# A change to a kernel

A Trainium2 kernel in Tile. Each change is traced through the code before it is run; then its result is given, and at the end why.

## The inputs

From the reference program:

~~~python
D_MODEL = 1024
BATCH = 1
SEQ = 1024
DEPTH = 1
D_MIX = D_MODEL
D_FOX = D_MIX // 2
D_RET = D_MIX - D_FOX
FOX_HEADS = 8
FOX_HEAD_DIM = D_FOX // FOX_HEADS
RET_HEADS = 4
RET_HEAD_DIM = D_RET // RET_HEADS
D_FF = 2816
BLOCK_Q = 128
RET_CHUNK = 128
ROPE_BASE = 10000.0
LN_EPS = 1e-5
N_MOD = 9
DEEPNORM_ALPHA = (2.0 * DEPTH) ** 0.25
DEEPNORM_BETA = (8.0 * DEPTH) ** -0.25
FFN_RES_WEIGHT = 0.5
SPLITS = [D_FOX, 2 * D_FOX, 3 * D_FOX, 3 * D_FOX + FOX_HEADS,
          3 * D_FOX + FOX_HEADS + D_RET, 3 * D_FOX + FOX_HEADS + 2 * D_RET,
          3 * D_FOX + FOX_HEADS + 3 * D_RET]
D_IN_PROJ = 3 * D_FOX + FOX_HEADS + 4 * D_RET
kernel_name = "fox_retnet_hymba_macaron_deepnorm_adaln"
_first_inputs = setup_inputs
_narrow_inputs = setup_inputs
~~~

The reference program's inputs, by name, type and shape:

~~~text
x: float32 [1, 1024, 1024]
c: float32 [1, 1024]
w_ada: float32 [1, 1024, 9216]
b_ada: float32 [1, 9216]
ffn1_w_gate: float32 [1, 1024, 2816]
ffn1_w_up: float32 [1, 1024, 2816]
ffn1_w_down: float32 [1, 2816, 1024]
ln1_g: float32 [1, 1024]
ln1_b: float32 [1, 1024]
w_in: float32 [1, 1024, 3592]
fox_b_f: float32 [1, 8]
ret_gn_g: float32 [1, 512]
ret_gn_b: float32 [1, 512]
w_o: float32 [1, 1024, 1024]
ln2_g: float32 [1, 1024]
ln2_b: float32 [1, 1024]
ffn2_w_gate: float32 [1, 1024, 2816]
ffn2_w_up: float32 [1, 1024, 2816]
ffn2_w_down: float32 [1, 2816, 1024]
ln3_g: float32 [1, 1024]
ln3_b: float32 [1, 1024]
~~~

## The kernel

This version passes the check below. Parts that the changes do not touch are left out, as marked.

~~~python
from contextlib import ExitStack
import numpy as np
import concourse.bass as bass
import concourse.tile as tile
from concourse import mybir
from concourse.masks import make_identity
from concourse._compat import with_exitstack
F32 = mybir.dt.float32
F32R = mybir.dt.float32r
BF16 = mybir.dt.bfloat16
AF = mybir.ActivationFunctionType
ALU = mybir.AluOpType
AX = mybir.AxisListType
P = 128
D = 1024
S = 1024
KT = D // P
TT = S // P
DFF = 2816
NF = DFF // P
FB = 3
ALPHA = 2.0 ** 0.25
EPS = 1e-5
FOX_H, FOX_D = 8, 64
RET_H, RET_D = 4, 128
C_FQ, C_FK, C_FV, C_FL = 0, 512, 1024, 1536
# ... lines 27 to 34 stand in the diff
    ang = (np.arange(S, dtype=np.float32)[:, None] * inv[None, :]).astype(np.float32)
    cos = np.cos(ang.astype(np.float64)).astype(np.float32).T
    sin = np.sin(ang.astype(np.float64)).astype(np.float32).T
    cosT = np.concatenate([cos, cos], axis=0)
    sinT = np.concatenate([-sin, sin], axis=0)
    lg = np.log1p(-np.power(2.0, -5.0 - np.arange(RET_H)))
    idx = np.arange(P, dtype=np.float64)
    dT = np.where(idx[None, :] >= idx[:, None], 1.0, 0.0)[:, None, :] * np.exp(-lg[None, :] * (idx[:, None] + 1.0))[:, :, None]
# ... lines 43 to 45 left out
    tri = np.where(idx[None, :] >= idx[:, None], 1.0, 0.0)
    tabs = {"cosT": cosT, "sinT": sinT, "dT": dT, "qdec": qdec, "kdec": kdec, "tri": tri}
    return {n: np.ascontiguousarray(a.astype(np.float32)) for n, a in tabs.items()}, [float(np.float32(v)) for v in cdec]
@with_exitstack
def layer(ctx, tc, t, out, cdec):
    nc = tc.nc
    V, A, G, T, Q = nc.vector, nc.scalar, nc.gpsimd, nc.tensor, nc.sync
    cp = ctx.enter_context(tc.tile_pool(name="cp", bufs=1))
    mp = ctx.enter_context(tc.tile_pool(name="mp", bufs=1))
    dp = ctx.enter_context(tc.tile_pool(name="dp", bufs=1, space=bass.MemoryType.DRAM))
    psum = {}
    def open_psum(stack, name, **banks):
        psum["pool"] = stack.enter_context(tc.tile_pool(name=name, bufs=1, space=bass.MemoryType.PSUM))
        psum["banks"] = banks
    def f32(x):
        return x.bitcast(F32)
    def bank(tag):
        return psum["pool"].tile([P, 512], F32, tag=tag, name="ps_" + tag, bufs=psum["banks"][tag])
    def slot(tag, bufs, shape, dtype):
        return mp.tile(shape, dtype, tag=tag, name=tag, bufs=bufs)
    def hslot():
        return slot("hT", 16, [P, 2, 512], F32R)
    def accslot(shape=(P, 1024)):
        return slot("acc", 8, list(shape), F32)
    def rawslot(shape):
        return slot("raw", 2, shape, F32)
    def wslot(shape):
        return slot("w", 6, shape, F32R)
    def rowslot(shape=(P, 1024), dtype=F32):
        return slot("row", 2, list(shape), dtype)
    def gateslot():
        return slot("gate", 2, [P, 1024], F32)
    def tmpslot(dtype=F32):
        return slot("tmp", 2, [P, 512], dtype)
# ... lines 80 to 87 stand in the diff
    Q.dma_start(rows, t["b_ada"].rearrange("o (k p) -> (o k) p", p=P))
    ident = cp.tile([P, P], F32, name="ident")
    make_identity(nc, ident)
    ident_b = cp.tile([P, P], BF16, name="ident_b")
    V.tensor_copy(ident_b, ident)
    cmask = cp.tile([P, P], BF16, name="cmask")
    G.memset(cmask, 0.0)
    G.affine_select(out=cmask, in_=cmask, compare_op=ALU.is_ge, fill=NEG, base=0,
                    pattern=[[-1, P]], channel_multiplier=1)
    ones = cp.tile([P, P], F32, name="ones")
    V.memset(ones, 1.0)
    ones_r = cp.tile([P, P], F32R, name="ones_r")
    V.tensor_copy(ones_r, ones)
    neghalf = cp.tile([P, 8], F32, name="neghalf")
    V.memset(neghalf, -0.5)
    pt = bank("o")
# ... lines 104 to 107 left out
    pt = bank("o")
# ... lines 109 to 113 left out
    def load_ln_cols():
        names = ("ln1_g", "ln1_b", "ln2_g", "ln2_b")
        r = slot("tmp", 2, [32, P], F32)
        for i, nm in enumerate(names):
            Q.dma_start(r[8 * i:8 * i + 8, :], t[nm].rearrange("o (k p) -> (o k) p", p=P))
        pt = bank("t")
# ... lines 120 to 124 left out
    mods = {}
    def mod_psum(v, wide=None):
        acc = rowslot()
        for k in range(KT):
            yield
            for h in range(1 if wide else 2):
                hs = slice(h * 512, (h + 1) * 512) if not wide else slice(0, 1024)
                raw = wide() if wide else tmpslot()
                Q.dma_start(raw, w_ada[k * P:(k + 1) * P, v * D + hs.start:v * D + hs.stop])
                if k == 0:
                    V.tensor_scalar(acc[:, hs], raw, cact[:, 0:1], None, ALU.mult)
                else:
                    V.scalar_tensor_tensor(acc[:, hs], raw, cact[:, k:k + 1], acc[:, hs], ALU.mult, ALU.add)
        yield
        ah, al = wslot([P, 1024]), wslot([P, 1024])
        split(ah, al, acc)
        yield
        pms = []
        for h in range(2):
            hs = slice(h * 512, (h + 1) * 512)
            pm = bank("a")
            T.matmul(pm, ones_r, ah[:, hs], start=True, stop=False)
            T.matmul(pm, ones_r, al[:, hs], start=False, stop=True)
            pms.append(pm)
        return pms
    def mod_row(v, scale, key, wide=None):
        pms = yield from mod_psum(v, wide)
        br = rowslot()
        Q.dma_start(br, t["b_ada"][0, v * D:(v + 1) * D].partition_broadcast(P))
        gb = gateslot()
        for h, pm in enumerate(pms):
            hs = slice(h * 512, (h + 1) * 512)
            V.tensor_tensor(gb[:, hs], pm, br[:, hs], ALU.add)
# ... lines 158 to 163 stand in the diff
            pms = yield from mod_psum(v)
            row = rowslot()
            for h, pm in enumerate(pms):
                A.copy(row[0:1, h * 512:(h + 1) * 512], pm[0:1, :])
            Q.dma_start(r16[8 * i:8 * i + 8, :], row[0:1, :].rearrange("o (k p) -> o k p", p=P))
        pt = bank("o")
        T.transpose(pt[:, :16], r16, ident[:16, :16])
        sc = cp.tile([P, 8], F32, name=f"sc{vsc}")
        a = cp.tile([P, 8], F32, name=f"a{vsc}")
        b = cp.tile([P, 8], F32, name=f"b{vsc}")
        V.scalar_tensor_tensor(sc, pt[:, 0:8], 1.0, bcol(vsc), ALU.add, ALU.add)
        V.tensor_tensor(b, pt[:, 8:16], bcol(vsh), ALU.add)
        V.tensor_tensor(a, ln_cols[gname], sc, ALU.mult)
        V.tensor_tensor(sc, ln_cols[bname], sc, ALU.mult)
        V.tensor_tensor(b, b, sc, ALU.add)
        mods[key] = (a, b)
    def mod_stream(*gens):
        for g in gens:
            yield from g
    def step(stream, n, until=None):
# ... lines 184 to 196 stand in the diff
        raw = rawslot([P, nk, n])
        c = 0
        for s in srcs:
            w = s.shape[1]
            Q.dma_start(raw[:, :, c:c + w], s[k0 * P:(k0 + nk) * P, :].rearrange("(k p) c -> p k c", p=P))
            c += w
        wh, wl = wslot([P, nk, n]), wslot([P, nk, n])
        split(wh, wl, raw, eng)
        return wh, wl
    def proj_mm(pb, w, hk, k):
        wh, wl = w
        T.matmul(pb, wh[:, k, :], hk[:, 0, :], start=k == 0, stop=False)
        T.matmul(pb, wh[:, k, :], hk[:, 1, :], start=False, stop=False)
        T.matmul(pb, wl[:, k, :], hk[:, 0, :], start=False, stop=k == KT - 1)
    def proj_T(hT, w, hf):
        pb = bank("a")
        for k in range(KT):
            proj_mm(pb, w, hT[k][hf], k)
        return pb
    def steps_T(hT, w, hf):
        pb = bank("a")
        for k in range(KT):
            proj_mm(pb, w, hT[k][hf], k)
            yield
        return pb
    def steps_rows(hT, ws, tt, n):
        hf, c0 = tt // 4, (tt % 4) * P
        pv = bank("a")
        for k in range(KT):
            wh, wl = (w[:, k % 4, :] for w in ws[k // 4])
            hh = hT[k][hf][:, 0, c0:c0 + P]
            hl = hT[k][hf][:, 1, c0:c0 + P]
            T.matmul(pv[:, :n], hh, wh, start=k == 0, stop=False)
            T.matmul(pv[:, :n], hh, wl, start=False, stop=False)
            T.matmul(pv[:, :n], hl, wh, start=False, stop=k == KT - 1)
            yield
        return pv
    def run(gen):
        while True:
            try:
                next(gen)
            except StopIteration as e:
                return e.value
    def row_bcast(name, scale):
        r = rowslot()
        Q.dma_start(r, t[name][0].partition_broadcast(P))
        if scale != 1.0:
            A.mul(r, r, scale)
        return r
    def stats(x):
        st = cp.tile([P, 2, 6], F32, tag="st", name="st", bufs=4)
        for h in range(2):
            V.bn_stats(st[:, h, :], x[:, h * 512:(h + 1) * 512])
        mv = cp.tile([P, 2], F32, tag="mv", name="mv", bufs=4)
        V.bn_aggr(mv, st)
# ... lines 252 to 258 stand in the diff
        V.tensor_scalar(x, x, mv[:, 0:1], rs, ALU.subtract, ALU.mult)
    def affine_rows(x, gr, br):
        G.tensor_tensor(x, x, gr, ALU.mult)
# ... lines 262 to 271 stand in the diff
            raw = rawslot([P, 1024])
            Q.dma_start(raw, wd[j * P:(j + 1) * P, :])
            G.tensor_tensor(raw, raw, mods[gate], ALU.mult)
            wh = fp.tile([P, 1024], F32R, tag="wd", name="wd", bufs=8)
            wl = fp.tile([P, 1024], F32R, tag="wd", name="wd", bufs=8)
            split(wh, wl, raw)
            return wh, wl
        for bi, blk in enumerate(BLOCKS):
            fs, wds = [], []
            for j in blk:
                pre = first.get(j, [None, None])
                w = [load_w([m[:, j * P:(j + 1) * P]]) if p is None else None for m, p in zip((wg, wu), pre)]
                if after is not None:
                    after(j, 0)
                fj = []
                for hf in range(2):
                    if hf == 1 and bi == 0 and j == blk[-1]:
                        if after is not None:
                            after(j, 1)
                        wds = [load_down(i) for i in blk]
                    pg, pu = (p[hf] if p is not None else proj_T(hT, m, hf) for m, p in zip(w, pre))
# ... lines 293 to 298 stand in the diff
                fs.append(fj)
                if bi > 0:
# ... lines 301 to 306 stand in the diff
                    fh = fs[i][hf][:, 0, c0:c0 + P]
                    fl = fs[i][hf][:, 1, c0:c0 + P]
                    wh, wl = wds[i]
                    st, sp = i == 0, i == len(blk) - 1
                    for dh in range(2):
                        dsl = slice(dh * 512, (dh + 1) * 512)
                        T.matmul(pb[dh], fh, wh[:, dsl], start=st, stop=False)
                        T.matmul(pb[dh], fh, wl[:, dsl], start=False, stop=False)
                    for dh in range(2):
                        dsl = slice(dh * 512, (dh + 1) * 512)
# ... lines 317 to 323 stand in the diff
    b1 = cp.tile([P, 8], F32, name="b1")
    x = t["x"][0]
# ... lines 326 to 331 stand in the diff
        wg, wu, wd = t["ffn1_w_gate"][0], t["ffn1_w_up"][0], t["ffn1_w_down"][0]
        pgu = {0: [[bank("a"), bank("a")], [bank("s"), bank("s")]], 1: [[bank("s"), bank("o")], None]}
        for _ in range(WARM):
            T.matmul(pgu[1][0][1][:, :P], ident_b, ident_b, start=True, stop=True)
        for j in range(KT):
            js = slice(j * P, (j + 1) * P)
            xr = fp.tile([P, 8, P], F32, tag="f", name="xr", bufs=8)
            Q.dma_start(xr, x[:, js].rearrange("(t p) c -> p t c", p=P))
            pm = bank("t")
            for i, (v, dst, extra) in enumerate(((0, b1, 0.0), (1, a1, 1.0))):
                wa = fp.tile([P, 8, P], F32, tag="wd" if v == 1 or j % 2 else "f", name="wa", bufs=8)
                last_dma = Q.dma_start(wa, w_ada[:, v * D + j * P:v * D + (j + 1) * P].rearrange("(k p) c -> p k c", p=P))
                if v == 0:
                    G.tensor_tensor(wa, wa, cact.unsqueeze(2).broadcast_to([P, 8, P]), ALU.mult)
# ... lines 346 to 358 left out
            if j == 0:
                ws0 = [load_w([wg[:, 0:P]]), load_w([wu[:, 0:P]])]
            elif j == 1:
                ws0.append(load_w([wg[:, P:2 * P]]))
            for hf in range(2):
                hT1[j][hf] = hslot()
                last_op = to_hT([xr[:, 4 * hf + i, :] for i in range(4)], a1[:, j:j + 1], b1[:, j:j + 1], hT1[j][hf])
            for tt in range(TT):
                A.mul(acc[tt][:, js], xr[:, tt, :], ALPHA)
            for hf in range(2):
                for w, pb in zip(ws0, (pgu[0][0], pgu[0][1], pgu[1][0])):
                    if j == 1 and w is ws0[2]:
                        proj_mm(pb[hf], w, hT1[0][hf], 0)
# ... lines 372 to 405 stand in the diff
        n = 264 if grp == 1 else 256
        c0 = C_FV + grp * 256
        ws = [load_w([w_in[:, c0:c0 + n]], nk=4, k0=4 * i, eng=G if grp == 0 else V) for i in range(2)]
        for tt in range(TT):
            pv = yield from steps_rows(hT2, ws, tt, n)
            vt[grp, tt] = [vp.tile([P, 2, 64], F32R, tag="v", name="v", bufs=32) for _ in range(4)]
            for i, v in enumerate(vt[grp, tt]):
                hi, lo = v[:, i % 2, :], v[:, 1 - i % 2, :]
                A.copy(hi, pv[:, i * 64:(i + 1) * 64])
# ... lines 415 to 423 stand in the diff
        cosT = rp.tile([P, S], F32, name="cosT")
        sinT = rp.tile([P, S], F32, name="sinT")
        def rotary(pb, hf, dst, scale):
            hs = slice(hf * 512, (hf + 1) * 512)
            sw = tmpslot()
            A.activation(sw[0:64, :], pb[64:128, :], AF.Copy, scale=scale)
            A.activation(sw[64:128, :], pb[0:64, :], AF.Copy, scale=scale)
# ... lines 431 to 437 stand in the diff
                Q.dma_start(cosT, t["cosT"])
                Q.dma_start(sinT, t["sinT"])
                Q.dma_start(dT, t["dT"])
                Q.dma_start(kdec, t["kdec"])
                Q.dma_start(qdec, t["qdec"])
# ... lines 443 to 458 stand in the diff
            st = rq.tile([P, TT, 6], F32, tag="rst", name="rst", bufs=1)
            mv = rq.tile([P, TT, 2], F32, tag="rmv", name="rmv", bufs=1)
            state = None
            for b in range(2):
                ch = range(4 * b, 4 * b + 4)
                pst = bank("s")
                for i in ch:
                    cs = slice(i * P, (i + 1) * P)
                    T.matmul(pst[:, (i % 4) * P:(i % 4 + 1) * P], kr[:, cs], qr[:, cs], start=True, stop=True)
                sT = rp.tile([P, 4, P], F32, tag="sk", name="sT", bufs=3)
                V.tensor_tensor(sT, pst.rearrange("p (c i) -> p c i", i=P), dT[:, h, :].unsqueeze(1).broadcast_to([P, 4, P]),
                                ALU.mult)
                kvs = [i for i in ch if i < TT - 1]
# ... lines 472 to 475 left out
                nk = len(kvs)
# ... lines 477 to 481 left out
                for i in ch:
                    cs = slice((i % 4) * P, (i % 4 + 1) * P)
                    T.matmul(po[:, cs], sT[:, i % 4, :], rv[:, i, :], start=True, stop=i == 0)
                    if i > 0:
                        T.matmul(po[:, cs], qr[:, i * P:(i + 1) * P], state, start=False, stop=True)
                    if i < TT - 1:
                        ns = rp.tile([P, P], F32, tag="state", name="state", bufs=2)
                        if state is None:
                            V.tensor_copy(ns, pkv[:, cs])
                        else:
                            V.scalar_tensor_tensor(ns, state, cdec[h], pkv[:, cs], ALU.mult, ALU.add)
                        state = ns
                A.activation(oh[:, 4 * b:4 * b + 4, :], po.rearrange("p (c i) -> p c i", i=P), AF.Copy, scale=qdec[:, h:h + 1])
# ... lines 495 to 500 stand in the diff
            G.tensor_tensor(rs, ve, neghalf, ALU.pow)
            gnr = [gn[:, i, h * P:(h + 1) * P] for i in range(2)]
            for b in range(2):
                bs = slice(4 * b, 4 * b + 4)
                for i in range(4 * b, 4 * b + 4):
                    V.tensor_scalar(oh[:, i, :], oh[:, i, :], mv[:, i, 0:1], rs[:, i:i + 1], ALU.subtract, ALU.mult)
                for gr, op in zip(gnr, (ALU.mult, ALU.add)):
                    G.tensor_tensor(oh[:, bs, :], oh[:, bs, :], gr.unsqueeze(1).broadcast_to([P, 4, P]), op)
                G.tensor_tensor(oh[:, bs, :], oh[:, bs, :], rg[:, bs, :], ALU.mult)
                pt = bank("t")
                for i in range(4):
                    T.transpose(pt[:, i * P:(i + 1) * P], oh[:, 4 * b + i, :], ident)
                for i in range(4):
                    A.copy(mix[4 * b + i][:, 4 + h, :], pt[:, i * P:(i + 1) * P])
# ... lines 515 to 573 stand in the diff
            Q.dma_start(f32(kb[64:68, :]), aug[8 * h + 4:8 * h + 8, :])
            for hf in range(2):
                hs = slice(hf * 512, (hf + 1) * 512)
                pb = yield from steps_T(hT2, w, hf)
                A.activation(q1[LO, hs], pb[LO, :], AF.Copy, scale=SC)
                G.tensor_scalar(qb[LO, hs], f32(q1[LO, hs]), 1.0, 1.0, ALU.mult, ALU.mult)
                V.scalar_tensor_tensor(q1[HI, hs], pb[LO, :], SC, f32(q1[LO, hs]), ALU.mult, ALU.subtract)
                A.copy(k1[HI, hs], pb[HI, :])
                G.tensor_scalar(k1[LO, hs], f32(k1[HI, hs]), 1.0, 1.0, ALU.mult, ALU.mult)
                V.tensor_tensor(kb[LO, hs], pb[HI, :], f32(k1[HI, hs]), ALU.subtract)
            projs[n] = (q1, qb, k1, kb)
        projs = {}
        npt = [0]
# ... lines 587 to 602 stand in the diff
                w = max(256, ln_)
                ks = slice(b * 512, b * 512 + w)
                pb = bank("s")
                diag = b == nb - 1
                T.matmul(pb[:, :w], q1[:, ts_], k1[:, ks], start=True, stop=False)
                T.matmul(pb[:, :w], qb[:, ts_], kb[:, ks], start=False, stop=not diag)
                if diag:
                    anchor[0] = T.matmul(pb[:, ln_ - P:ln_], ident_b, cmask, start=False, stop=True).ins
                V.tensor_reduce(nm[:, b:b + 1], pb[:, :ln_], AX.X, ALU.max, negate=True)
                banks.append((pb, ln_))
            if nb == 2:
                V.tensor_tensor(nm[:, 0:1], nm[:, 0:1], nm[:, 1:2], ALU.min)
            for b, (pb, ln_) in enumerate(banks):
                A.activation(pr[:, b * 512:b * 512 + ln_], pb[:, :ln_], AF.Exp, bias=nm[:, 0:1],
# ... lines 617 to 623 stand in the diff
        def fox_turn(c, m, prs):
            pt = bank("t")
            npt[0] += 1
            pT = slot("gate" if npt[0] % 3 == 0 else "row", 2, [P, 2, 2, 256], F32R)
            for s in range(2):
                kt = 2 * m + s
                for i in range(2):
                    if kt <= 2 * c + i:
                        anchor[0] = T.transpose(pt[:, s * 256 + i * P:s * 256 + (i + 1) * P],
                                                prs[i][:, kt * P:(kt + 1) * P], ident).ins
            ptv = pt.rearrange("p (s q) -> p s q", s=2)
            if m < c:
                split(pT[:, 0, :, :], pT[:, 1, :, :], ptv)
# ... lines 637 to 641 left out
        def fox_values(h, c, m, po, pT):
            for s in range(2):
                kt = 2 * m + s
                vst = vt[h // 4, kt][h % 4].rearrange("p s d -> p (s d)")
                T.matmul(po[:, :256], vst, pT[:, 0, s, :], start=kt == 0, stop=False)
                T.matmul(po[:, :256], vst, pT[:, 1, s, :], start=False, stop=kt == 2 * c + 1)
        def fox_out(h, c, po):
            own, oth = (LO, HI) if h % 2 == 0 else (HI, LO)
            ot = tmpslot()
            A.copy(ot[own, :256], po[oth, :256])
            for i in range(2):
                V.tensor_tensor(mix[2 * c + i][own, h // 2, :], po[own, i * P:(i + 1) * P], ot[own, i * P:(i + 1) * P],
                                ALU.add)
        order = [4, 5, 6, 7, 0, 1, 2, 3]
# ... lines 656 to 665 stand in the diff
            for n, k in enumerate(WO_ORDER):
                raw = rawslot([P, 2, 512])
# ... lines 668 to 676 stand in the diff
            h, prs, nxt = order[n], nxt, []
            po = bank("o")
            pend = None
            todo = [0, 1] if u + 1 < len(units) else []
            if todo:
                while units[u + 1][0] not in projs:
                    next(stream)
            for m in range(c + 1):
                pT = fox_turn(c, m, prs)
                if todo:
                    nxt.append(fox_scores(*units[u + 1], todo.pop(0)))
# ... lines 688 to 691 left out
                if pend is not None:
                    fox_values(h, c, m - 1, po, pend)
                pend = pT
            while todo:
                nxt.append(fox_scores(*units[u + 1], todo.pop(0)))
            while any((h // 4, kt) not in vt for kt in range(2 * c + 2)):
                next(stream)
            fox_values(h, c, c, po, pend)
# ... lines 700 to 738 stand in the diff
            if tt < TT - 1:
                norm(acc[tt])
                affine_rows(acc[tt], mods["g"], mods["b"])
            else:
                mv, rs = stats(acc[tt])
                V.scalar_tensor_tensor(acc[tt], acc[tt], mv[:, 0:1], mods["g"], ALU.subtract, ALU.mult)
                V.scalar_tensor_tensor(acc[tt], acc[tt], rs, mods["b"], ALU.mult, ALU.add)
            A.dma_start(out[0, tt * P:(tt + 1) * P, :], acc[tt])
        ffn(hT3, t["ffn2_w_gate"][0], t["ffn2_w_up"][0], t["ffn2_w_down"][0], "g3", acc, finish3, fp, after=after3)
_INS = ["x", "c", "w_ada", "b_ada", "ffn1_w_gate", "ffn1_w_up", "ffn1_w_down", "ln1_g", "ln1_b",
        "w_in", "fox_b_f", "ret_gn_g", "ret_gn_b", "w_o", "ln2_g", "ln2_b",
        "ffn2_w_gate", "ffn2_w_up", "ffn2_w_down", "ln3_g", "ln3_b"]
def build(arrays):
# ... lines 752 to 757 left out
    _, cdec = shape_tables()
# ... lines 759 to 761 left out
def kernel(**inputs):
    from concourse.bass_utils import run_bass_kernel_spmd
    tables, _ = shape_tables()
# ... lines 765 to 769 left out
~~~

## The check

Each version is built for the chip and then run in the instruction-level simulator with its race detector on. The run must end, and the outputs must be finite and agree with the reference within bounds. A version can fail by a data race, a semaphore race, a deadlock, NaN or inf, wrong values, a read of memory that it has not written, or a refusal by the build. The simulator fills memory that was never written with NaN and refuses most reads of bytes that still belong to an earlier tile. Tile gives a tile its slot at its first write; tiles of one tag take their slots in the order in which the code first writes them, while other ready work may be reordered; a deadlock over slots is found when the kernel is built. The race detector takes semaphore waits and drains, with what follows from them, as order. Queue order serves between TensorE's matmuls and transposes, except in the row-tile case below; on another engine it does not order a compute instruction's write after an earlier compute instruction's read, whatever the distance. It also counts as data races, when nothing orders them, two engines on one PSUM bank and 32-partition quadrant, reads included; two matmuls from different row tiles of one tiling mode into one bank and quadrant; and two Pool instructions in which different Q7 cores both read or both write the same 16 partitions, the cores being counted from each operand's start partition. A wait on an engine's compute instruction covers its earlier compute instructions. Most reads of SBUF or PSUM bytes last written under another tensor's name are refused, padding included.

## Change 1, to the kernel above

~~~diff
--- before.py
+++ after.py
@@ -27,8 +27,9 @@
 C_RQ, C_RK, C_RV, C_RG = 1544, 2056, 2568, 3080
 NEG = -3.0e38
 WARM = 70
+MOD_FROM = 2
 FOX_BANKS = dict(a=2, s=3, t=2, o=1)
-FOX_PER = [1.6, 1.6, 1.6, 5.0, 4.0, 2.0, 0, 0]
+FOX_PER = [1.9, 1.9, 1.9, 1.9, 1.9, 1.9, 4, 4]
 def shape_tables():
     half = RET_D // 2
     inv = (10000.0 ** (-np.arange(half, dtype=np.float64) / half)).astype(np.float32)
@@ -80,8 +81,7 @@
     def split(h, l, src, eng=None):
         A.copy(h, src)
         (eng or V).tensor_tensor(l, src, f32(h), ALU.subtract)
-    pst1 = ctx.enter_context(ExitStack())
-    open_psum(pst1, "psum1", a=2, s=3, t=2, o=1)
+    open_psum(ctx, "psum", a=2, s=3, t=2, o=1)
     crow = slot("tmp", 2, [8, P], F32)
     Q.dma_start(crow, t["c"].rearrange("o (k p) -> (o k) p", p=P))
     rows = slot("tmp", 2, [72, P], F32)
@@ -158,6 +158,15 @@
         if scale != 1.0:
             A.mul(gb, gb, scale)
         mods[key] = gb
+    def mod_kept(v, scale, dst):
+        pms = yield from mod_psum(v)
+        br = rowslot()
+        Q.dma_start(br[0:1, :], t["b_ada"][:, v * D:(v + 1) * D])
+        for h, pm in enumerate(pms):
+            hs = slice(h * 512, (h + 1) * 512)
+            V.tensor_tensor(br[0:1, hs], pm[0:1, :], br[0:1, hs], ALU.add)
+        V.tensor_scalar(br[0:1, :], br[0:1, :], scale, None, ALU.mult)
+        Q.dma_start(dst, br[0:1, :])
     def mod_affine(vsh, vsc, gname, bname, key):
         r16 = cp.tile([16, P], F32, tag="r16", name="r16", bufs=1)
         for i, v in enumerate((vsc, vsh)):
@@ -184,13 +193,17 @@
         for _ in range(n):
             if next(stream, stream) is stream or until in mods:
                 break
-    def to_hT(src_blocks, a_col, b_col, dst):
+    late = [None] * 3
+    def to_hT(src_blocks, a_col, b_col, dst, on_v=False):
         pt = bank("t")
         for i, blk in enumerate(src_blocks):
-            T.transpose(pt[:, i * P:(i + 1) * P], blk, ident)
+            late[2] = T.transpose(pt[:, i * P:(i + 1) * P], blk, ident).ins
         h = tmpslot()
         A.activation(dst[:, 0, :], pt, AF.Identity, bias=b_col, scale=a_col)
-        A.activation(h, pt, AF.Identity, bias=b_col, scale=a_col)
+        if on_v:
+            V.tensor_scalar(h, pt, a_col, b_col, ALU.mult, ALU.add)
+        else:
+            A.activation(h, pt, AF.Identity, bias=b_col, scale=a_col)
         return V.tensor_tensor(dst[:, 1, :], h, f32(dst[:, 0, :]), ALU.subtract)
     def load_w(srcs, nk=KT, k0=0, eng=None):
         n = sum(s.shape[1] for s in srcs)
@@ -252,7 +265,7 @@
         ve = cp.tile([P, 1], F32, tag="ve", name="ve", bufs=4)
         V.tensor_scalar_add(ve, mv[:, 1:2], EPS)
         rs = cp.tile([P, 1], F32, tag="rs", name="rs", bufs=4)
-        G.tensor_tensor(rs, ve, neghalf[:, 0:1], ALU.pow)
+        late[1] = G.tensor_tensor(rs, ve, neghalf[:, 0:1], ALU.pow).ins
         return mv, rs
     def norm(x):
         mv, rs = stats(x)
@@ -262,10 +275,12 @@
         G.tensor_tensor(x, x, br, ALU.add)
     def new_hT():
         return [[None, None] for _ in range(KT)]
+    def block_to_hT(acc, hf, k, a, b, hT):
+        hT[k][hf] = hslot()
+        to_hT([acc[4 * hf + i][:, k * P:(k + 1) * P] for i in range(4)], a[:, k:k + 1], b[:, k:k + 1], hT[k][hf], k % 2 == 1)
     def half_to_hT(acc, hf, a, b, hT):
         for k in range(KT):
-            hT[k][hf] = hslot()
-            to_hT([acc[4 * hf + i][:, k * P:(k + 1) * P] for i in range(4)], a[:, k:k + 1], b[:, k:k + 1], hT[k][hf])
+            block_to_hT(acc, hf, k, a, b, hT)
     BLOCKS = [[3 * i, 3 * i + 1, 3 * i + 2] for i in range(6)] + [[18, 19, 20, 21]]
     def ffn(hT, wg, wu, wd, gate, acc, finish, fp, first={}, after=None):
         def load_down(j):
@@ -293,6 +308,8 @@
                     s = fp.tile([P, 512], F32, tag="s", name="s", bufs=2)
                     A.activation(s, pg, AF.Silu)
                     V.tensor_tensor(s, s, pu, ALU.mult)
+                    if after is not None:
+                        after(j, 2)
                     ft = fp.tile([P, 2, 512], F32R, tag="f", name="f", bufs=8)
                     split(ft[:, 0, :], ft[:, 1, :], s)
                     fj.append(ft)
@@ -301,6 +318,8 @@
                     wds.append(load_down(j))
             last_block = bi == len(BLOCKS) - 1
             for tt in range(TT):
+                if after is not None:
+                    after(blk[-1], 3)
                 hf, c0 = tt // 4, (tt % 4) * P
                 pb = [bank("s"), bank("t")]
                 for i in range(len(blk)):
@@ -317,7 +336,7 @@
                         T.matmul(pb[dh], fl, wh[:, dsl], start=False, stop=sp)
                 for dh in range(2):
                     dsl = slice(dh * 512, (dh + 1) * 512)
-                    V.tensor_tensor(acc[tt][:, dsl], pb[dh], acc[tt][:, dsl], ALU.add)
+                    late[0] = V.tensor_tensor(acc[tt][:, dsl], pb[dh], acc[tt][:, dsl], ALU.add).ins
                 if last_block:
                     finish(tt)
     a1 = cp.tile([P, 8], F32, name="a1")
@@ -326,6 +345,7 @@
     hT1, hT2, hT3 = new_hT(), new_hT(), new_hT()
     acc = [accslot() for _ in range(TT)]
     res = dp.tile([TT, P, 1024], F32, name="res")
+    g3row = dp.tile([1, 1024], F32, name="g3row")
     w_in = t["w_in"][0]
     with ExitStack() as ph:
         fp = ph.enter_context(tc.tile_pool(name="ffn1", bufs=1))
@@ -372,34 +392,33 @@
                     if len(ws0) > 2 or w is not None:
                         proj_mm(pb[hf], w, hT1[j][hf], j)
         stream = mod_stream(mod_row(2, 0.5, "g1", lambda: fp.tile([P, 1024], F32, tag="wd", name="wa", bufs=8)), mod_affine(3, 4, "ln1_g", "ln1_b", "a2"),
-                            mod_row(5, 1.0, "g2"), mod_affine(6, 7, "ln2_g", "ln2_b", "a3"))
+                            mod_row(5, 1.0, "g2"), mod_affine(6, 7, "ln2_g", "ln2_b", "a3"),
+                            mod_kept(8, 0.5, g3row))
         def after1(j, part):
             if part == 1:
                 step(stream, 20 if "g1" not in mods else 0, "g1")
-            elif j == 2:
+            elif j == 2 and part == 0:
                 load_ln_cols()
                 with tc.issue_after(last_dma.ins), tc.issue_after(last_op.ins):
                     step(stream, 4)
-            elif j == 1:
+            elif j == 1 and part == 0:
                 with tc.issue_after(last_dma.ins), tc.issue_after(last_op.ins):
                     step(stream, 6)
-            elif j > 2:
-                step(stream, 3)
-            if j == NF - 3:
+            elif j > 2 and part >= MOD_FROM:
+                with tc.issue_after(late[0]):
+                    step(stream, 1)
+            if part == 0 and j == NF - 3:
                 step(stream, 100)
                 mods["g"] = row_bcast("ln1_g", ALPHA)
                 mods["b"] = row_bcast("ln1_b", ALPHA)
         def finish1(tt):
             norm(acc[tt])
-            if tt % 4 == 3:
-                half_to_hT(acc, tt // 4, *mods["a2"], hT2)
-                for i in range(tt - 3, tt + 1):
-                    affine_rows(acc[i], mods["g"], mods["b"])
-                    A.dma_start(res[i], acc[i])
+            if tt == 3:
+                half_to_hT(acc, 0, *mods["a2"], hT2)
         ffn(hT1, wg, wu, wd, "g1", acc, finish1, fp, first=pgu, after=after1)
-    mix = [accslot((P, KT, P)) for _ in range(TT)]
     mh = ctx.enter_context(ExitStack())
     vp = mh.enter_context(tc.tile_pool(name="vp", bufs=1))
+    rq = mh.enter_context(tc.tile_pool(name="ret_late", bufs=1))
     fl_z = cp.tile([P, TT, FOX_H], F32, name="fl_z")
     bf = cp.tile([P, FOX_H], F32, name="bf")
     def fox_v(grp, vt):
@@ -415,9 +434,46 @@
                 V.tensor_tensor(lo, pv[:, i * 64:(i + 1) * 64], f32(hi), ALU.subtract)
             if grp == 1:
                 V.tensor_tensor(fl_z[:, tt, :], pv[:, 256:264], bf, ALU.add)
+    aug = dp.tile([64, S], F32, name="aug")
+    def forget_rows():
+        row = rowslot()
+        ag = row[:, :512].rearrange("p (t h r) -> p t h r", h=FOX_H, r=8)
+        e, u, chs = (row[:, o:o + 64].rearrange("p (t h) -> p t h", h=FOX_H) for o in (512, 576, 640))
+        tri = row[:, 704:832]
+        Q.dma_start(tri, t["tri"])
+        V.scalar_tensor_tensor(e, fl_z, -1.0, fl_z, ALU.mult, ALU.min)
+        A.activation(e, e, AF.Exp)
+        V.tensor_scalar_add(u, e, 1.0)
+        V.tensor_scalar_min(fl_z, fl_z, 0.0)
+        V.scalar_tensor_tensor(e, u, -1.0, e, ALU.add, ALU.subtract)
+        A.activation(u, u, AF.Ln)
+        V.tensor_tensor(e, e, u, ALU.subtract)
+        V.tensor_tensor(fl_z, fl_z, e, ALU.add)
+        pre, cum = e, u
+        V.memset(pre[:, 0, :], 0.0)
+        for tt in range(1, TT):
+            V.tensor_tensor(pre[:, tt, :], pre[:, tt - 1, :], fl_z[:, tt - 1, :], ALU.add)
+        yield
+        pc = bank("a")
+        T.matmul(pc[:, :64], ones, pre.rearrange("p t h -> p (t h)"), start=True, stop=False)
+        T.matmul(pc[:, :64], tri, fl_z.rearrange("p t h -> p (t h)"), start=False, stop=True)
+        V.tensor_copy(cum, pc[:, :64].rearrange("p (t h) -> p t h", h=FOX_H))
+        ch = chs.bitcast(F32R)
+        V.tensor_copy(ch, cum)
+        V.memset(ag, 1.0)
+        V.tensor_copy(ag[:, :, :, 2], f32(ch))
+        V.tensor_tensor(ag[:, :, :, 3], cum, f32(ch), ALU.subtract)
+        V.tensor_scalar(ag[:, :, :, 4:6], ag[:, :, :, 2:4], -1.0, None, ALU.mult)
+        yield
+        for hf in range(2):
+            pt = bank("t")
+            for i in range(4):
+                T.transpose(pt[:64, i * P:(i + 1) * P], ag[:, 4 * hf + i, :, :].rearrange("p h r -> p (h r)"), ident)
+            tm = tmpslot()
+            A.copy(tm[:64, :], pt[:64, :])
+            Q.dma_start(aug[:, hf * 512:(hf + 1) * 512], tm[:64, :])
     with ExitStack() as ph:
         rp = ph.enter_context(tc.tile_pool(name="ret", bufs=1))
-        rq = ph.enter_context(tc.tile_pool(name="ret_late", bufs=1))
         dT = rp.tile([P, RET_H, P], F32, name="dT")
         kdec = rp.tile([P, RET_H], F32, name="kdec")
         qdec = rp.tile([P, RET_H], F32, name="qdec")
@@ -431,7 +487,7 @@
             V.scalar_tensor_tensor(dst[:, hs], pb, scale, cosT[:, hs], ALU.mult, ALU.mult)
             G.tensor_tensor(sw, sw, sinT[:, hs], ALU.mult)
             V.tensor_tensor(dst[:, hs], dst[:, hs], sw, ALU.add)
-        def ret_proj(h):
+        def ret_proj(h, between=iter(())):
             ws = [load_w([w_in[:, C_RV + h * P:C_RV + (h + 1) * P], w_in[:, C_RG + h * P:C_RG + (h + 1) * P]],
                          nk=4, k0=4 * i) for i in range(2)]
             if h == 0:
@@ -443,16 +499,31 @@
                 Q.dma_start(bf, t["fox_b_f"][0].partition_broadcast(P))
             rv = rq.tile([P, TT, P], F32, tag="rv", name="rv", bufs=2)
             rg = rq.tile([P, TT, P], F32, tag="rg", name="rg", bufs=2)
-            for tt in range(TT):
-                pv = run(steps_rows(hT2, ws, tt, 256))
-                A.copy(rv[:, tt, :], pv[:, 0:P])
-                A.activation(rg[:, tt, :], pv[:, P:2 * P], AF.Silu)
             qr = rp.tile([P, S], F32, tag="qr", name="qr", bufs=2)
             kr = rp.tile([P, S], F32, tag="kr", name="kr", bufs=2)
+            def values(tts):
+                for tt in tts:
+                    pv = run(steps_rows(hT2, ws, tt, 256))
+                    A.copy(rv[:, tt, :], pv[:, 0:P])
+                    A.activation(rg[:, tt, :], pv[:, P:2 * P], AF.Silu)
+            if h > 0:
+                values(range(TT))
+                next(between, None)
             for c0, dst, scale in ((C_RQ, qr, 1.0), (C_RK, kr, RET_D ** -0.5)):
                 w = load_w([w_in[:, c0 + h * P:c0 + (h + 1) * P]])
-                for hf in range(2):
-                    rotary(proj_T(hT2, w, hf), hf, dst, scale)
+                if h == 0 and dst is qr:
+                    values(range(4))
+                    q = steps_T(hT2, w, 0)
+                    for k in range(KT):
+                        block_to_hT(acc, 1, k, *mods["a2"], hT2)
+                        with tc.issue_after(late[2]):
+                            next(q)
+                    rotary(run(q), 0, dst, scale)
+                    values(range(4, TT))
+                else:
+                    rotary(proj_T(hT2, w, 0), 0, dst, scale)
+                rotary(proj_T(hT2, w, 1), 1, dst, scale)
+                next(between, None)
             return rv, rg, qr, kr
         def ret_head(h, rv, rg, qr, kr):
             oh = rq.tile([P, TT, P], F32, tag="oh", name="oh", bufs=1)
@@ -495,6 +566,8 @@
                 for i in ch:
                     V.bn_stats(st[:, i, :], oh[:, i, :])
                     V.bn_aggr(mv[:, i, :], st[:, i, :])
+            return oh, rg, mv
+        def ret_out(h, oh, rg, mv):
             ve = rq.tile([P, TT], F32, tag="rve", name="rve", bufs=1)
             V.tensor_scalar_add(ve, mv[:, :, 1], EPS)
             rs = rq.tile([P, TT], F32, tag="rrs", name="rrs", bufs=1)
@@ -515,59 +588,37 @@
         gn = rowslot((P, 2, 512))
         for i, nm in enumerate(("ret_gn_g", "ret_gn_b")):
             Q.dma_start(gn[:, i, :], t[nm][0].partition_broadcast(P))
+        vt = {}
         cur = ret_proj(0)
+        for tt in range(TT):
+            with tc.issue_after(late[1]):
+                affine_rows(acc[tt], mods["g"], mods["b"])
+            A.dma_start(res[tt], acc[tt])
+        mix = [accslot((P, KT, P)) for _ in range(TT)]
         for h in range(RET_H):
-            ret_head(h, *cur)
-            cur = ret_proj(h + 1) if h < RET_H - 1 else None
-        vt = {}
-        run(fox_v(1, vt))
-    pst1.close()
+            head = ret_head(h, *cur)
+            if h == RET_H - 1:
+                break
+            ret_out(h, *head)
+            between = iter(())
+            if h == RET_H - 2:
+                run(fox_v(1, vt))
+                between = forget_rows()
+                next(between)
+            cur = ret_proj(h + 1, between)
+        run(fox_v(0, vt))
     with ExitStack() as ph:
-        open_psum(ph, "psum2", **FOX_BANKS)
-        xp = ph.enter_context(tc.tile_pool(name="fox", bufs=1))
-        q2 = [xp.tile([P, S], F32R, name=f"q2_{i}") for i in range(2)]
-        k2 = [xp.tile([P, S], F32R, name=f"k2_{i}") for i in range(2)]
+        xe = ph.enter_context(tc.tile_pool(name="fox", bufs=1))
+        q2 = [xe.tile([P, S], F32R, name=f"q2_{i}") for i in range(2)]
+        k2 = [xe.tile([P, S], F32R, name=f"k2_{i}") for i in range(2)]
         for i in range(2):
             V.memset(f32(q2[i][64:128, :]), 0.0)
             V.memset(f32(k2[i][64:128, :]), 0.0)
-        tri = xp.tile([P, P], F32, name="tri")
-        Q.dma_start(tri, t["tri"])
-        NB = [P, TT, FOX_H]
-        e, u = (xp.tile(NB, F32, name=n) for n in ("fl_e", "fl_u"))
-        V.scalar_tensor_tensor(e, fl_z, -1.0, fl_z, ALU.mult, ALU.min)
-        A.activation(e, e, AF.Exp)
-        V.tensor_scalar_add(u, e, 1.0)
-        V.tensor_scalar_min(fl_z, fl_z, 0.0)
-        V.scalar_tensor_tensor(e, u, -1.0, e, ALU.add, ALU.subtract)
-        A.activation(u, u, AF.Ln)
-        V.tensor_tensor(e, e, u, ALU.subtract)
-        V.tensor_tensor(fl_z, fl_z, e, ALU.add)
-        pre, cum = e, u
-        V.memset(pre[:, 0, :], 0.0)
-        for tt in range(1, TT):
-            V.tensor_tensor(pre[:, tt, :], pre[:, tt - 1, :], fl_z[:, tt - 1, :], ALU.add)
-        pc = bank("o")
-        T.matmul(pc[:, :64], ones, pre.rearrange("p t h -> p (t h)"), start=True, stop=False)
-        T.matmul(pc[:, :64], tri, fl_z.rearrange("p t h -> p (t h)"), start=False, stop=True)
-        V.tensor_copy(cum, pc[:, :64].rearrange("p (t h) -> p t h", h=FOX_H))
-        ch = xp.tile(NB, F32R, name="fl_ch")
-        V.tensor_copy(ch, cum)
-        ag = rowslot((P, TT, FOX_H, 8))
-        V.memset(ag, 1.0)
-        V.tensor_copy(ag[:, :, :, 2], f32(ch))
-        V.tensor_tensor(ag[:, :, :, 3], cum, f32(ch), ALU.subtract)
-        V.tensor_scalar(ag[:, :, :, 4:6], ag[:, :, :, 2:4], -1.0, None, ALU.mult)
-        aug = xp.tile([64, S], F32, name="aug")
-        for hf in range(2):
-            pt = bank("t")
-            for i in range(4):
-                T.transpose(pt[:64, i * P:(i + 1) * P], ag[:, 4 * hf + i, :, :].rearrange("p h r -> p (h r)"), ident)
-            A.copy(aug[:, hf * 512:(hf + 1) * 512], pt[:64, :])
         SC = FOX_D ** -0.5
         LO, HI = slice(0, 64), slice(64, 128)
         def fox_proj(h, n, projs):
-            q1 = xp.tile([P, S], F32R, tag="q1", name="q1", bufs=2)
-            k1 = xp.tile([P, S], F32R, tag="k1", name="k1", bufs=2)
+            q1 = xe.tile([P, S], F32R, tag="q1", name="q1", bufs=2)
+            k1 = xe.tile([P, S], F32R, tag="k1", name="k1", bufs=2)
             qb, kb = q2[n % 2], k2[n % 2]
             w = load_w([w_in[:, c0 + h * 64:c0 + (h + 1) * 64] for c0 in (C_FQ, C_FK)], eng=G if n else V)
             Q.dma_start(f32(qb[64:68, :]), aug[8 * h:8 * h + 4, :])
@@ -587,16 +638,19 @@
         anchor = [None]
         def pull():
             with tc.issue_after(anchor[0]):
-                next(stream, None)
+                if ready[0] > at[0]:
+                    at[0] = next(rows)
+                else:
+                    next(stream, None)
         def fox_scores(n, c, i):
             q1, qb, k1, kb = projs[n]
             tt = 2 * c + i
             kl = (tt + 1) * P
-            pr = xp.tile([P, S], F32, tag="p", name="p", bufs=4)
+            pr = rq.tile([P, TT, P], F32, tag=("rv", "rg")[i], name="p", bufs=2).rearrange("p t c -> p (t c)")
             ts_ = slice(tt * P, kl)
             nb = (kl + 511) // 512
-            nm = xp.tile([P, 2], F32, tag="nm", name="nm", bufs=4)
-            lsum = xp.tile([P, 2], F32, tag="lsum", name="lsum", bufs=4)
+            nm = xe.tile([P, 2], F32, tag="nm", name="nm", bufs=4)
+            lsum = xe.tile([P, 2], F32, tag="lsum", name="lsum", bufs=4)
             banks = []
             for b in range(nb):
                 ln_ = min(512, kl - b * 512)
@@ -617,7 +671,7 @@
                              accum_out=lsum[:, b:b + 1])
             if nb == 2:
                 V.tensor_tensor(lsum[:, 0:1], lsum[:, 0:1], lsum[:, 1:2], ALU.add)
-            rl = xp.tile([P, 1], F32, tag="rl", name="rl", bufs=4)
+            rl = xe.tile([P, 1], F32, tag="rl", name="rl", bufs=4)
             V.reciprocal(rl, lsum[:, 0:1])
             G.tensor_scalar(pr[:, :kl], pr[:, :kl], rl, 1.0, ALU.mult, ALU.mult)
             return pr
@@ -656,10 +710,9 @@
         def ahead():
             for n in range(1, FOX_H):
                 yield from fox_proj(order[n], n, projs)
-                if n == 4:
-                    yield from fox_v(0, vt)
         stream = ahead()
         run(fox_proj(order[0], 0, projs))
+        ret_out(RET_H - 1, *head)
         wo = {}
         WO_ORDER = [4, 5, 6, 7, 2, 3, 0, 1]
         def load_wo():
@@ -668,9 +721,29 @@
                 Q.dma_start(raw, t["w_o"][0][k * P:(k + 1) * P, :].rearrange("p (s c) -> p s c", s=2))
                 wo[k] = (hslot(), hslot())
                 split(*wo[k], raw, (G, V)[n % 2])
+        def out_rows():
+            for tt in range(TT):
+                mh_, ml_ = wslot([P, KT, P]), wslot([P, KT, P])
+                split(mh_, ml_, mix[tt])
+                acc[tt] = accslot()
+                Q.dma_start(acc[tt], res[tt])
+                for dh in range(2):
+                    dsl = slice(dh * 512, (dh + 1) * 512)
+                    pb = bank("a")
+                    for n, k in enumerate(WO_ORDER):
+                        T.matmul(pb, mh_[:, k, :], wo[k][0][:, dh, :], start=n == 0, stop=False)
+                        T.matmul(pb, mh_[:, k, :], wo[k][1][:, dh, :], start=False, stop=False)
+                        T.matmul(pb, ml_[:, k, :], wo[k][0][:, dh, :], start=False, stop=n == KT - 1)
+                        yield tt + (n == KT - 1 and dh == 1)
+                    tm = tmpslot()
+                    V.tensor_tensor(tm, pb, mods["g2"][:, dsl], ALU.mult)
+                    V.tensor_tensor(acc[tt][:, dsl], acc[tt][:, dsl], tm, ALU.add)
+                norm(acc[tt])
         units = [(n, c) for n in range(FOX_H - 2) for c in range(4)]
         units += [(n, c) for c in range(4) for n in (FOX_H - 2, FOX_H - 1)]
         PER = FOX_PER
+        ready, at = [0], [0]
+        rows = out_rows()
         nxt = [fox_scores(0, 0, i) for i in range(2)]
         owed = 0.0
         for u, (n, c) in enumerate(units):
@@ -700,39 +773,23 @@
             fox_out(h, c, po)
             if not wo and FOX_H - 1 in projs:
                 load_wo()
-        for tt in range(TT):
-            mh_, ml_ = wslot([P, KT, P]), wslot([P, KT, P])
-            split(mh_, ml_, mix[tt])
-            acc[tt] = accslot()
-            Q.dma_start(acc[tt], res[tt])
-            for dh in range(2):
-                dsl = slice(dh * 512, (dh + 1) * 512)
-                pb = bank("a")
-                for n, k in enumerate(WO_ORDER):
-                    T.matmul(pb, mh_[:, k, :], wo[k][0][:, dh, :], start=n == 0, stop=False)
-                    T.matmul(pb, mh_[:, k, :], wo[k][1][:, dh, :], start=False, stop=False)
-                    T.matmul(pb, ml_[:, k, :], wo[k][0][:, dh, :], start=False, stop=n == KT - 1)
-                tm = tmpslot()
-                V.tensor_tensor(tm, pb, mods["g2"][:, dsl], ALU.mult)
-                V.tensor_tensor(acc[tt][:, dsl], acc[tt][:, dsl], tm, ALU.add)
-            norm(acc[tt])
+            if h == order[-1]:
+                ready[0] = 2 * c + 2
+        run(rows)
     mh.close()
-    open_psum(ctx, "psum3", a=2, s=3, t=2, o=1)
     for hf in range(2):
         half_to_hT(acc, hf, *mods["a3"], hT3)
     g2r = row_bcast("ln2_g", ALPHA)
     b2r = row_bcast("ln2_b", ALPHA)
     for tt in range(TT):
-        affine_rows(acc[tt], g2r, b2r)
+        with tc.issue_after(late[1]):
+            affine_rows(acc[tt], g2r, b2r)
     with ExitStack() as ph:
         fp = ph.enter_context(tc.tile_pool(name="ffn2", bufs=1))
-        stream3 = mod_row(8, 0.5, "g3")
+        mods["g3"] = gateslot()
+        Q.dma_start(mods["g3"], g3row[0].partition_broadcast(P))
         def after3(j, part):
-            if part == 1:
-                step(stream3, 20, "g3")
-            elif j < 3:
-                step(stream3, (0, 5, 5)[j])
-            if j == 9:
+            if j == 9 and part == 0:
                 mods["g"] = row_bcast("ln3_g", 1.0)
                 mods["b"] = row_bcast("ln3_b", 1.0)
         def finish3(tt):
~~~

### Trace

1. Hunks in order.
 - Constants: `MOD_FROM = 2` is new and `FOX_PER` changes.
 - One PSUM pool `psum` (a=2, s=3, t=2, o=1) replaces psum1, psum2 and psum3.
 - `mod_kept` stores modulation row 8 to DRAM tile `g3row` through a `row` slot.
 - `late` holds instructions for `issue_after`; `to_hT` gains `on_v`.
 - `block_to_hT` is factored out; `ffn` calls `after` with parts 2 and 3.
 - `after1` and `finish1` change; the second half of `hT2` moves into `ret_proj(0)`.
 - `rq` (tags rv, rg, oh among others) moves to `mh`; `mix` is allocated later.
 - `forget_rows` replaces the inline forget-gate code; `aug` becomes a DRAM tile.
 - `ret_head` is split, with `ret_out` as its tail.
 - `fox_v(1)` moves before the projection of head 3, and `run(fox_v(0, vt))` moves before the fox phase, out of `ahead`.
 - `pr` uses tags rv/rg; `out_rows` becomes a generator pulled under the fox units.
 - `g3` is read back from `g3row`.

2. `late` values. Is `tc.issue_after(late[0])` reached with None? It needs `j > 2 and part >= MOD_FROM`. Block 0 gives part 3 only with `blk[-1]` = 2, so the first use is j=3, part 2, in block 1. The down loop of block 0 has by then set `late[0]`. `late[1]` is set by `norm` and `late[2]` by `to_hT` before each use. Closed.

3. Modulation stream. Each `mod_psum` yields 8+1+1 = 10 times. The generators yield 10, 20, 10, 20 and 10, a total of 70. `step(stream, 100)` at j=19, part 0 finishes whatever is left, so `g3row` is written before ffn2. `after1` names `part == 0` for `load_ln_cols` and the row broadcasts, so the new parts do not repeat them.

4. `ret_proj(0)`. `values(range(4))` reads `hT2[k][0]`, written by `half_to_hT(acc, 0, ...)` at tt=3. `steps_T(hT2, w, 0)` also reads half 0. The eight `block_to_hT(acc, 1, k, ...)` calls write half 1 before `values(range(4, TT))` and the half-1 rotary. `run(q)` after eight yields returns the bank. `affine_rows` follows in the code, so it changes `acc` after the transposes have read it. `gn` waits for a `row` slot still held by `mods["g"]` or `mods["b"]`; those are released by `affine_rows`, which needs no `row` tile. Closed.

5. `forget_rows`. It runs after `run(fox_v(1, vt))`, which fills `fl_z`. The first `next` covers the vector part; in `ret_proj(3)` the calls of `next(between, None)` come after `values`, after q and after k: segment two, segment three with the DMAs to `aug`, end. In one row tile, columns 0–511 are `ag`, 512–703 are e, u and ch, and 704–831 are `tri`: disjoint, and each is written before it is read.

6. The v tiles. The writer, unchanged by any hunk, is
`vt[grp, tt] = [vp.tile([P, 2, 64], F32R, tag="v", name="v", bufs=32) for _ in range(4)]`.
One call of `fox_v` makes 8 × 4 = 32 tiles, so both groups make 64. Tag `v` has 32 slots. Group 1 fills all 32: trip tt=0 takes four, tt=4 reaches twenty, tt=7 reaches thirty-two. The only reads of these tiles as matmul operands are in `fox_values`: `vst = vt[h // 4, kt][h % 4]`. Group 1 serves heads 4 to 7, units n=0 to 3.

7. Does group 0 find slots? Formerly `yield from fox_v(0, vt)` stood in `ahead` after `n == 4`, so the early group-1 heads could free slots first. That is removed, and `run(fox_v(0, vt))` now stands after the last `ret_head`, before `run(fox_proj(order[0], 0, projs))`. At group 0, tt=0, `A.copy(hi, pv[:, i * 64:(i + 1) * 64])` is the first write of the thirty-third tile. A slot comes only from the release of a group-1 tile, hence only after a `fox_values` of heads 4 to 7.

8. Can the scheduler run those `fox_values` early? Other ready work may be reordered, so the dependency must be followed. `fox_values` for head 4 needs `pT`, from `fox_turn` on `prs`, from `fox_scores`, which reads `projs[0]`. `fox_proj(order[0], 0, projs)` gets that from `pb = yield from steps_T(hT2, w, hf)`, whose bank is `bank("a")`.

9. Bank tag `a` has 2 slots. `steps_rows` of group 0 takes one for each tt: `pv = bank("a")`. The tiles for tt=0 and tt=1 are written by matmuls and wait for their copies into v tiles, which have no slot. The tile for tt=2 then has no bank. Tiles of one tag are first written in code order, and all eight group-0 banks precede the first bank of `fox_proj`. So the projection cannot overtake them even though its inputs are ready.

10. The cycle: group-0 copies wait for a v slot; the slot waits for `fox_values` of heads 4 to 7; that waits for `projs[0]`; that waits for an `a` bank; the banks wait for the group-0 copies. No reordering breaks any link. Other work cannot help: `ret_out` uses bank `t` and reads no v tile.

11. Remaining places.
 - `out_rows`: `ready` becomes 2c+2 after head `order[-1]` = 3 finishes c. Head 2 goes just before it, so `mix[2c]` and `mix[2c+1]` are complete. `load_wo` precedes that assignment.
 - `pr`: rv and rg give two slots each, as four did before; the view `p t c -> p (t c)` covers 1024 columns.
 - `on_v`: a Vector `tensor_scalar` reading PSUM into SBUF is legal by the Trainium skill's PSUM page.
 - `g3`: `g3row[0].partition_broadcast(P)` reads the row that `mod_kept` wrote, under the same DRAM tile.
 - SBUF: the pool totals cannot be formed from the printed lines; `p` tiles leave, and `rq` now lives on into the fox phase beside `xe`.

12. Weighing. Steps 6 to 10 hold on every schedule: 64 tiles are wanted with 32 slots before any reader can run, and the bank tag closes the loop. A space refusal cannot be excluded but has no support in the lines. Nothing else found fails. The forecast is a deadlock over slots, found when the kernel is built.

Verdict before the run: it deadlocks (chance of passing: 3 in 100).

### Result

The version deadlocked.

~~~text
DeadlockException: Deadlock detected!
Tile acc_10571 (needed by I-10572, InstDMACopy from kernel.py::729) is waiting for a slot of tag 'acc' (without tag= or offset=, a tile's tag is its name) of pool 'mp' (bufs=8); all of that tag's slots are held by acc_5879, acc_5880, acc_5881, acc_5882, acc_5883, acc_5884, acc_5885, acc_5886.
Tile w_8297 (needed by I-8299, InstTensorCopy from kernel.py::82) is waiting for a slot of tag 'w' (without tag= or offset=, a tile's tag is its name) of pool 'mp' (bufs=6); all of that tag's slots are held by w_7818, w_7819, w_7824, w_7825, w_8141, w_8142.
Tile raw_8856 (needed by I-8857, InstDMACopy from kernel.py::214) is waiting for a slot of tag 'raw' (without tag= or offset=, a tile's tag is its name) of pool 'mp' (bufs=2); all of that tag's slots are held by raw_8294, raw_8538.
Tile v_7853 (needed by I-7857, InstTensorCopy from kernel.py::433) is waiting for a slot of tag 'v' (without tag= or offset=, a tile's tag is its name) of pool 'vp' (bufs=32); all of that tag's slots are held by v_7036, v_7037, v_7038, v_7039, v_7074, v_7075, v_7076, v_7077, v_7112, v_7113, v_7114, v_7115, v_7150, v_7151, v_7152, v_7153, v_7188, v_7189, v_7190, v_7191, v_7226, v_7227, v_7228, v_7229, v_7264, v_7265, v_7266, v_7267, v_7302, v_7303, v_7304, v_7305.
Tile ps_a_7902 (needed by I-7903, InstMatmult from kernel.py::242) is waiting for a slot of tag 'a' of pool 'psum' (bufs=2); all of that tag's slots are held by ps_a_7828, ps_a_7865.
If the tiles on a line above must be live at the same time, raise bufs= for their tag or give some of them another tag.
  line 824, in kernel: nc = build(arrays)
  line 816, in build: with tile.TileContext(nc, schedule_with_timeline_sim=True) as tc:
~~~

## Trying a fix

Steps 6 to 10 found it: v_7853 is group 0's first tile and the thirty-third of tag `v`, the 32 slots of `v` hold group 1, and ps_a_7828 and ps_a_7865 fill tag `a` before ps_a_7902. A repair can put group 0 behind the projections of heads 4 to 7; 64 slots cost 16 KiB more.

~~~diff
--- before.py
+++ after.py
@@ -30,5 +30,5 @@
 MOD_FROM = 2
 FOX_BANKS = dict(a=2, s=3, t=2, o=1)
-FOX_PER = [1.9, 1.9, 1.9, 1.9, 1.9, 1.9, 4, 4]
+FOX_PER = [1.6, 1.6, 1.6, 5.0, 4.0, 2.0, 4, 4]
 def shape_tables():
     half = RET_D // 2
@@ -607,5 +607,4 @@
                 next(between)
             cur = ret_proj(h + 1, between)
-        run(fox_v(0, vt))
     with ExitStack() as ph:
         xe = ph.enter_context(tc.tile_pool(name="fox", bufs=1))
@@ -711,4 +710,6 @@
             for n in range(1, FOX_H):
                 yield from fox_proj(order[n], n, projs)
+                if n == 4:
+                    yield from fox_v(0, vt)
         stream = ahead()
         run(fox_proj(order[0], 0, projs))
~~~

All `a` banks of the projections for n=0 to 4 now precede those of `fox_v(0, vt)`, so heads 4 to 7 can run and free 32 `v` slots. The first six pacing values fit the 64 steps returned to the stream; the last two still pull `out_rows`. No pool grows. The remaining risk is a second fault, in the early output rows, the moved retention tail or the pool totals, that the deadlock hid. Chance of passing: 80 in 100.

The patched version passed the check.

The patched version builds and passes, so the slot cycle is gone and no second fault stopped this check; it was not run on a chip. The patch cures the fault by putting group 0 back in the stream, with no order added beyond that. It gives up the early `fox_v(0, vt)` and the change's first six values of `FOX_PER`. The pacing hunk was not tested alone, so whether it is needed is not proven. The lines that spend `FOX_PER` are left out, so what the try says of pacing cannot be checked from the printed code.

## Why change 1 failed

The deciding rule is from the check text: tiles of one tag are first written in code order, and a slot is taken at the first write. Before the change, group 0 stood in `ahead` after `n == 4`, when the projections for n=0 to 4 were already written, so every reader of group 1 could run and free its slots without a bank behind group 0.

On a chip. The build stops while the instructions are being ordered, so no program exists and nothing reaches a chip.

The trace in hindsight. Steps 6 to 10 decided it and hold. The trace did not name the waits on `w`, `raw` and `acc`, which are likely consequences: they went away with the cycle. Step 11 left the SBUF total open; the patched version enlarges no pool of the change and builds, so the pools fit. Its points on `out_rows`, `pr` and `g3` agree with the pass. No second fault showed.

To carry over. When a producer is moved ahead of the work whose reads free the slots it needs, count the live tiles of that tag against `bufs`, then check whether the freeing work needs anything that waits for the blocked producer: its result, or a slot of another tag, here `a`, that it holds or has to write first in code order.
